# Down-projection operands stored as full-width hi/lo tiles in a new pool, with a per-chunk table of column cuts

A Trainium2 kernel in Tile, reviewed for correctness before it was run.

## The reference

~~~python
import jax, jax.numpy as jnp
from jax import lax
import numpy as np
D_MODEL = 2048
BATCH = 1
SEQ = 512
DEPTH = 1
DEC_BATCH = 8
DEC_SEQ = 1
PAST_LEN = 4096
PAGE_SIZE = 128
MIX_WIDTH = D_MODEL
A_WIDTH = MIX_WIDTH // 2
B_WIDTH = MIX_WIDTH - A_WIDTH
A_HEADS = 8
A_HEAD_DIM = A_WIDTH // A_HEADS
A_CHUNK = 128
B_HEADS = 8
B_KEY_DIM = 128
B_VAL_DIM = B_WIDTH // B_HEADS
B_QF_WIDTH = B_HEADS * B_KEY_DIM
B_CHUNK = 64
D_FF = -(-8 * D_MODEL // (3 * 256)) * 256
IN_WIDTH = 2 * A_WIDTH + 2 * B_QF_WIDTH + 2 * B_WIDTH
SPLITS = [A_WIDTH, 2 * A_WIDTH, 2 * A_WIDTH + B_QF_WIDTH, 2 * A_WIDTH + 2 * B_QF_WIDTH,
          2 * A_WIDTH + 2 * B_QF_WIDTH + B_WIDTH]
EPS = 1e-6
kernel_name = "hybrid_gmlp_hgrn2_decode_step"
def rms_norm(x, g):
    x32 = x.astype(jnp.float32)
    y = x32 * lax.rsqrt(jnp.mean(x32 * x32, axis=-1, keepdims=True) + EPS)
    return (y * g.astype(jnp.float32)).astype(x.dtype)
def layer_norm(x, g, b):
    x32 = x.astype(jnp.float32)
    mu = jnp.mean(x32, axis=-1, keepdims=True)
    xc = x32 - mu
    y = xc * lax.rsqrt(jnp.mean(xc * xc, axis=-1, keepdims=True) + EPS)
    return (y * g.astype(jnp.float32) + b.astype(jnp.float32)).astype(x.dtype)
def chunk_spatial_gating(u, v, w_s, b_s):
    bn, L, _ = v.shape
    pad = (-L) % A_CHUNK
    n = (L + pad) // A_CHUNK
    vp = jnp.pad(v, ((0, 0), (0, pad), (0, 0))).reshape(bn, n, A_CHUNK, A_HEADS, A_HEAD_DIM)
    mask = jnp.tril(jnp.ones((A_CHUNK, A_CHUNK), dtype=bool))
    w = jnp.where(mask, w_s, 0.0).astype(v.dtype)
    s = jnp.einsum('hts,bnshd->bnthd', w, vp) + b_s.T[:, :, None].astype(v.dtype)
    s = s.reshape(bn, n * A_CHUNK, A_WIDTH)[:, :L]
    return u * s
def hgrn2_recurrence(q, z_f, i_in, S0, lb):
    bn, L = q.shape[0], q.shape[1]
    z = z_f.astype(jnp.float32)
    lb = lb.astype(jnp.float32)
    logf = jnp.logaddexp(jnp.log(lb), jnp.log1p(-lb) + jax.nn.log_sigmoid(z))
    k = (1.0 - lb) * jax.nn.sigmoid(-z)
    qf = jax.nn.silu(q.astype(jnp.float32))
    vf = i_in.astype(jnp.float32)
    C = min(B_CHUNK, L)
    pad = (-L) % C
    n = (L + pad) // C
    def to_chunks(a):
        a = jnp.pad(a, ((0, 0), (0, pad), (0, 0), (0, 0)))
        return jnp.moveaxis(a.reshape(bn, n, C, a.shape[2], a.shape[3]), 1, 0)
    qc, lfc, kc, vc = to_chunks(qf), to_chunks(logf), to_chunks(k), to_chunks(vf)
    mask = jnp.tril(jnp.ones((C, C), dtype=bool))[None, :, :, None, None]
    def step(S, inp):
        qb, lfb, kb, vb = inp
        bcum = jnp.cumsum(lfb, axis=1)
        o_inter = jnp.einsum('bthk,bhkv->bthv', qb * jnp.exp(bcum), S)
        diff = bcum[:, :, None] - bcum[:, None, :]
        decay = jnp.exp(jnp.where(mask, diff, -jnp.inf))
        attn = jnp.einsum('bthk,btshk,bshk->btsh', qb, decay, kb)
        o_intra = jnp.einsum('btsh,bshv->bthv', attn, vb)
        blast = bcum[:, -1]
        S_new = jnp.exp(blast)[..., None] * S + jnp.einsum(
            'bshk,bshv->bhkv', kb * jnp.exp(blast[:, None] - bcum), vb)
        return S_new, o_inter + o_intra
    S_fin, o = lax.scan(step, S0.astype(jnp.float32), (qc, lfc, kc, vc))
    o = jnp.moveaxis(o, 0, 1).reshape(bn, n * C, B_HEADS, B_VAL_DIM)[:, :L]
    return o, S_fin
def trunk_layer(x, S0, lb, g_mix_pre, g_mix_post, w_in, ln_g, ln_b, w_s, b_s,
                g_out, w_out, g_ffn_pre, g_ffn_post, w_gate, w_up, w_down):
    bn, L, _ = x.shape
    h = rms_norm(x, g_mix_pre)
    proj = h @ w_in.astype(x.dtype)
    u, v, q, zf, ib, g = jnp.split(proj, SPLITS, axis=-1)
    u = jax.nn.gelu(u, approximate=False)
    v = layer_norm(jax.nn.gelu(v, approximate=False), ln_g, ln_b)
    o_a = chunk_spatial_gating(u, v, w_s, b_s)
    v_rows = v[:, ((L - 1) // A_CHUNK) * A_CHUNK:]
    o_b, S_new = hgrn2_recurrence(q.reshape(bn, L, B_HEADS, B_KEY_DIM),
                                  zf.reshape(bn, L, B_HEADS, B_KEY_DIM),
                                  ib.reshape(bn, L, B_HEADS, B_VAL_DIM), S0, lb)
    o_b = o_b * lax.rsqrt(jnp.mean(o_b * o_b, axis=-1, keepdims=True) + EPS)
    o_b = o_b * g_out.astype(jnp.float32).reshape(B_HEADS, B_VAL_DIM)
    o_b = (o_b.reshape(bn, L, B_WIDTH) * jax.nn.silu(g.astype(jnp.float32))).astype(x.dtype)
    mix = jnp.concatenate([o_a, o_b], axis=-1) @ w_out.astype(x.dtype)
    x = x + rms_norm(mix, g_mix_post)
    h = rms_norm(x, g_ffn_pre)
    f = (jax.nn.silu(h @ w_gate.astype(x.dtype)) * (h @ w_up.astype(x.dtype))) @ w_down.astype(x.dtype)
    x = x + rms_norm(f, g_ffn_post)
    return x, S_new, v_rows
def setup_inputs(seed: int = 0) -> dict:
    key = jax.random.key(seed)
    ks = jax.random.split(key, 20)
    nrm = jax.random.normal
    f32 = jnp.float32
    return {
        "x_prompt": nrm(ks[0], (BATCH, SEQ, D_MODEL), f32),
        "x_sample": nrm(ks[1], (DEC_BATCH, DEC_SEQ, D_MODEL), f32),
        "state_hgrn": nrm(ks[2], (DEPTH, DEC_BATCH, B_HEADS, B_KEY_DIM, B_VAL_DIM), f32),
        "norm_mix_pre": 1.0 + 0.05 * nrm(ks[3], (DEPTH, D_MODEL), f32),
        "norm_mix_post": 1.0 + 0.05 * nrm(ks[4], (DEPTH, D_MODEL), f32),
        "w_in": nrm(ks[5], (DEPTH, D_MODEL, IN_WIDTH), f32) * D_MODEL ** -0.5,
        "ln_v_gain": 1.0 + 0.05 * nrm(ks[6], (DEPTH, A_WIDTH), f32),
        "ln_v_bias": 0.02 * nrm(ks[7], (DEPTH, A_WIDTH), f32),
        "spatial_w": nrm(ks[8], (DEPTH, A_HEADS, A_CHUNK, A_CHUNK), f32) * A_CHUNK ** -0.5,
        "spatial_b": 1.0 + 0.1 * nrm(ks[9], (DEPTH, A_HEADS, A_CHUNK), f32),
        "lb_param": 0.5 * nrm(ks[10], (DEPTH, B_QF_WIDTH), f32),
        "hgrn_out_gain": 1.0 + 0.05 * nrm(ks[11], (DEPTH, B_WIDTH), f32),
        "w_out": nrm(ks[12], (DEPTH, MIX_WIDTH, D_MODEL), f32) * MIX_WIDTH ** -0.5,
        "norm_ffn_pre": 1.0 + 0.05 * nrm(ks[13], (DEPTH, D_MODEL), f32),
        "norm_ffn_post": 1.0 + 0.05 * nrm(ks[14], (DEPTH, D_MODEL), f32),
        "w_gate": nrm(ks[15], (DEPTH, D_MODEL, D_FF), f32) * D_MODEL ** -0.5,
        "w_up": nrm(ks[16], (DEPTH, D_MODEL, D_FF), f32) * D_MODEL ** -0.5,
        "w_down": nrm(ks[17], (DEPTH, D_FF, D_MODEL), f32) * D_FF ** -0.5,
    }
def reference(x_prompt, x_sample, state_hgrn, norm_mix_pre, norm_mix_post, w_in,
              ln_v_gain, ln_v_bias, spatial_w, spatial_b, lb_param, hgrn_out_gain,
              w_out, norm_ffn_pre, norm_ffn_post, w_gate, w_up, w_down):
    lb_cum = jnp.cumsum(jax.nn.softmax(lb_param.astype(jnp.float32), axis=0), axis=0)
    lb_all = (lb_cum - lb_cum[0:1]).reshape(DEPTH, B_HEADS, B_KEY_DIM)
    def run(x, S_in):
        S_out, v_out = [], []
        for l in range(DEPTH):
            x, S_l, v_l = trunk_layer(
                x, S_in[l], lb_all[l], norm_mix_pre[l], norm_mix_post[l], w_in[l],
                ln_v_gain[l], ln_v_bias[l], spatial_w[l], spatial_b[l], hgrn_out_gain[l],
                w_out[l], norm_ffn_pre[l], norm_ffn_post[l], w_gate[l], w_up[l], w_down[l])
            S_out.append(S_l.astype(S_in.dtype))
            v_out.append(v_l)
        return x, jnp.stack(S_out), jnp.stack(v_out)
    S_zero = jnp.zeros((DEPTH, BATCH, B_HEADS, B_KEY_DIM, B_VAL_DIM), state_hgrn.dtype)
    y_prompt, state_hgrn_prompt, state_v_prompt = run(x_prompt, S_zero)
    y_sample, state_hgrn_sample, state_v_sample = run(x_sample, state_hgrn)
    return (y_prompt, y_sample, state_hgrn_prompt, state_hgrn_sample, state_v_prompt, state_v_sample)
_drawn_inputs = setup_inputs
def setup_inputs(seed=0):
    import zlib
    import numpy as np
    out = dict(_drawn_inputs(seed))
    spreads = {}
    factors = {'ln_v_bias': 2.871}
    for name, (base, spread) in spreads.items():
        noise = np.random.default_rng([zlib.crc32(name.encode()), seed]).standard_normal(out[name].shape)
        drawn = base * np.exp(spread * noise) if base else spread * noise
        out[name] = __import__('jax').numpy.asarray(drawn.astype(out[name].dtype))
    for name, factor in factors.items():
        out[name] = (out[name] * factor).astype(out[name].dtype)
    return out
~~~

## The kernel before

This version passed the check below.

~~~python
from contextlib import ExitStack
import concourse.bass as bass
import concourse.tile as tile
from concourse import mybir
from concourse._compat import with_exitstack
F32 = mybir.dt.float32
F32R = mybir.dt.float32r
I32 = mybir.dt.int32
BF16 = mybir.dt.bfloat16
AF = mybir.ActivationFunctionType
ALU = mybir.AluOpType
PSUM = bass.MemoryType.PSUM
P = 128
NP = 512
NS = 8
T = NP + NS
HT = T // 2
D = 2048
KT = D // P
FF = 5632
FT = FF // P
H = 8
EPS = 1e-6
CHUNKS = (4, 8, 8, 8, 8, 8)
NSK = 4
LEVELS = (32, 8, 2)
@with_exitstack
def trunk(ctx: ExitStack, tc: tile.TileContext, a: dict):
    nc = tc.nc
    vec, act, pe, sp = nc.vector, nc.scalar, nc.tensor, nc.sync
    cp = ctx.enter_context(tc.tile_pool(name="cp", bufs=1))
    wp = ctx.enter_context(tc.tile_pool(name="wp", bufs=4, side="right"))
    ap_ = ctx.enter_context(tc.tile_pool(name="ap", bufs=64))
    phc = ExitStack()
    cc = phc.enter_context(tc.tile_pool(name="cc", bufs=16, side="right"))
    st = ctx.enter_context(tc.tile_pool(name="st", bufs=2))
    mm = ctx.enter_context(tc.tile_pool(name="mm", bufs=5, space=PSUM))
    ax = ctx.enter_context(tc.tile_pool(name="ax", bufs=3, space=PSUM))
    def const(name, dt=F32):
        t = cp.tile(list(a[name].shape), dt, name=name)
        sp.dma_start(t, a[name])
        return t
    def bank():
        return ax.tile([P, 512], F32, tag="ax", name="ax")
    def cols(h):
        return slice(h * HT, (h + 1) * HT)
    def part(pool, tag, bufs, dt=F32):
        return pool.tile([P, HT], dt, tag=tag, name=tag, bufs=bufs)
    def full(pool, tag, bufs=1, dt=F32):
        return pool.tile([P, T], dt, tag=tag, name=tag, bufs=bufs)
    queue, ready = [], []
    def want(src, n):
        queue.append(lambda: whole(src, n))
    def raw_piece(src, n, parts=1):
        raw = wp.tile([P, 1024], F32, tag="wr", name="wr", bufs=3)
        w = n // parts
        for i in range(parts):
            sp.dma_start(raw[:, i * w:(i + 1) * w], src[:, i * w:(i + 1) * w])
        return raw
    def whole(src, n):
        return halved(raw_piece(src, n), n)
    def halved(raw, n=1024):
        hi = wp.tile([P, 1024], F32R, tag="wh", name="wh", bufs=4)
        act.copy(hi[:, :n], raw[:, :n])
        lo = wp.tile([P, 1024], F32R, tag="wl", name="wl", bufs=4)
        vec.tensor_tensor(out=lo[:, :n], in0=raw[:, :n], in1=hi[:, :n].bitcast(F32), op=ALU.subtract)
        return hi, lo
    def fetch():
        ready.append(queue.pop(0)())
    def pieces(n, ahead=2):
        while queue and len(ready) < n + ahead:
            fetch()
        return [ready.pop(0) for _ in range(n)]
    def product(ws, xs, h, place=None):
        ps = place() if place else mm.tile([P, 512], F32, tag="mm", name="mm")
        n = len(xs)
        for k, x in enumerate(xs):
            wh, wl = ws[k // 8]
            xh, xl = x[h]
            c = slice((k % 8) * P, (k % 8) * P + P)
            pe.matmul(ps[:, :HT], lhsT=wh[:, c], rhs=xh, start=(k == 0), stop=False)
            pe.matmul(ps[:, :HT], lhsT=wh[:, c], rhs=xl, start=False, stop=False)
            pe.matmul(ps[:, :HT], lhsT=wl[:, c], rhs=xh, start=False, stop=(k == n - 1))
        return ps[:, :HT]
    def split(x, pool, tag, bufs, scale=None):
        hi = part(pool, tag, bufs, F32R)
        lo = part(pool, tag, bufs, F32R)
        if scale is None:
            act.copy(hi, x)
            vec.tensor_tensor(out=lo, in0=x, in1=hi.bitcast(F32), op=ALU.subtract)
        else:
            act.mul(hi, x, scale)
            vec.scalar_tensor_tensor(out=lo, in0=x, scalar=scale, in1=hi.bitcast(F32), op0=ALU.mult, op1=ALU.subtract)
        return hi, lo
    def log_exp():
        tc.keep_in_program_order(act.preload_act_table_set("natural_log_exp_and_others"))
    def inv_rms(sq, n, tag="rr", load=True):
        m = part(st, "rm", 2)
        r = part(st, tag, 2)
        b = part(st, "sq", 3)
        ps = bank()
        pe.matmul(ps[:, :HT], lhsT=ones, rhs=sq, start=True, stop=True)
        if load:
            log_exp()
        vec.tensor_scalar(out=m, in0=ps[:, :HT], scalar1=1.0 / n, scalar2=EPS, op0=ALU.mult, op1=ALU.add)
        act.activation(r, m, AF.Ln)
        act.activation(r, r, AF.Exp, scale=-0.5)
        vec.scalar_tensor_tensor(out=b, in0=r, scalar=-0.5, in1=m, op0=ALU.mult, op1=ALU.mult)
        vec.tensor_tensor(out=b, in0=b, in1=r, op=ALU.mult)
        vec.scalar_tensor_tensor(out=r, in0=b, scalar=1.5, in1=r, op0=ALU.add, op1=ALU.mult)
        return r
    def add_square(acc, x, first):
        if first:
            act.square(acc, x)
            return
        s = part(st, "sq", 3)
        act.square(s, x)
        vec.tensor_tensor(out=acc, in0=acc, in1=s, op=ALU.add)
    for m in range(2, 48):
        for j in range(2):
            want(a["w_in"][m, j], 1024)
    vecs = const("vecs")
    g1, gp, g2, gf = (vecs[:, 16 * i:16 * i + 16] for i in range(4))
    lng, lnb, hog, lbp = (vecs[:, 64 + 8 * i:72 + 8 * i] for i in range(4))
    ones = cp.tile([P, P], F32, name="ones")
    vec.memset(ones, 1.0)
    log_exp()
    ph0 = ExitStack()
    xp = ph0.enter_context(tc.tile_pool(name="xp", bufs=16))
    x0, w0 = [], [[], []]
    for i in range(KT):
        x0.append(full(xp, "x0", 16))
        if i == 0:
            sp.dma_start(x0[i], a["xT"][i])
        if i % 4 == 0:
            c = slice((i % 8) * P, (i % 8 + 4) * P)
            for m in range(2):
                if i % 8 == 0:
                    w0[m].append(wp.tile([P, 1024], F32, tag="wr", name="wr", bufs=3))
                sp.dma_start(w0[m][-1][:, c], a["w_in"][m, i // 8][:, c])
        if i:
            sp.dma_start(x0[i], a["xT"][i])
    sqs = []
    def square(i):
        sqs.append(full(cc, "C", 16))
        ins = act.square(sqs[i], x0[i])
        if i:
            vec.tensor_tensor(out=sqs[0], in0=sqs[0], in1=sqs[i], op=ALU.add)
        return ins
    X = []
    first = [mm.tile([P, 512], F32, tag="mm", name="mm") for _ in range(4)]
    W = [[], []]
    for k in range(KT):
        X.append([split(x0[k][:, cols(h)], ap_, "A", 64, g1[:, k:k + 1]) for h in range(2)])
        for m in range(2):
            if k % 8 == 0:
                W[m].append([wp.tile([P, 1024], F32R, tag=t, name=t) for t in ("wh", "wl")])
            hi, lo = W[m][-1]
            raw = w0[m][k // 8]
            if k % 4 == 0:
                for o, n in ((0, 1), (1, 3)) if k == 0 else ((k % 8, 4),):
                    c = slice(o * P, (o + n) * P)
                    act.copy(hi[:, c], raw[:, c])
                    vec.tensor_tensor(out=lo[:, c], in0=raw[:, c], in1=hi[:, c].bitcast(F32), op=ALU.subtract)
            c = slice((k % 8) * P, (k % 8 + 1) * P)
            for h in range(2):
                ps = first[2 * m + h][:, :HT]
                xh, xl = X[k][h]
                pe.matmul(ps, lhsT=hi[:, c], rhs=xh, start=(k == 0), stop=False)
                pe.matmul(ps, lhsT=lo[:, c], rhs=xh, start=False, stop=False)
                pe.matmul(ps, lhsT=hi[:, c], rhs=xl, start=False, stop=(k == KT - 1))
        if k < 3:
            square(k)
    fetch()
    while len(sqs) < KT:
        tc.keep_in_program_order(square(len(sqs)))
    acc = [sqs[0][:, cols(h)] for h in range(2)]
    first = [ps[:, :HT] for ps in first]
    ph0.close()
    ident = const("ident")
    keep = cp.tile([P, NP], BF16, name="keep")
    vec.memset(keep, 1.0)
    vec.memset(keep.rearrange("p (n t) -> p n t", t=32)[:, :, 0:1], 0.0)
    masks = {h: const(f"mask{h}", I32) for h in LEVELS[1:]}
    mone = const("mask1", I32)
    mdiag = const("mdiag", I32)
    w00 = cp.tile([P, H], F32, name="w00")
    sp.dma_start(w00, a["spatial_wT"][0, :, 0].partition_broadcast(P))
    lb = cp.tile([P, H], F32, name="lb")
    oml = cp.tile([P, H], F32, name="oml")
    le, lr = cp.tile([P, H], F32, name="le"), cp.tile([P, H], F32, name="lr")
    vec.tensor_tensor(out=le, in0=lbp, in1=lbp, op=ALU.subtract)
    act.activation(le, le, AF.Exp)
    vec.reciprocal(lr, le)
    vec.tensor_tensor(out=le, in0=le, in1=lr, op=ALU.mult)
    vec.tensor_tensor(out=lb, in0=le, in1=le, op=ALU.subtract)
    vec.tensor_scalar(out=oml, in0=lb, scalar1=-1.0, scalar2=1.0, op0=ALU.mult, op1=ALU.add)
    behind = []
    def step():
        for g in list(behind):
            if next(g, StopIteration) is StopIteration:
                behind.remove(g)
    ws = pieces(2)
    first += [product(ws, X, 0), product(ws, X, 1, bank)]
    ph1 = ExitStack()
    hp = ph1.enter_context(tc.tile_pool(name="hp", bufs=1))
    rstd = [None, None]
    V = []
    O = [None] * 16
    def project(tag, early=()):
        z = full(hp, tag)
        ws = None
        for h in range(2):
            if first:
                ps = first.pop(0)
            else:
                ws = ws or pieces(2)
                ps = product(ws, X, h, bank if h in early else None)
            if rstd[h] is None:
                rstd[h] = inv_rms(acc[h], D, "rstd", load=False)
            vec.tensor_tensor(out=z[:, cols(h)], in0=ps, in1=rstd[h], op=ALU.mult)
            if h == 0:
                step()
        return z
    vsum = [part(st, "acc", 2) for _ in range(2)]
    def layer_norm():
        yield
        mu = full(hp, "sg")
        for h in range(2):
            ps = bank()
            pe.matmul(ps[:, :HT], lhsT=ones, rhs=vsum[h], start=True, stop=True)
            vec.tensor_scalar(out=mu[:, cols(h)], in0=ps[:, :HT], scalar1=1.0 / 1024, scalar2=None, op0=ALU.mult)
        for i in range(8):
            vec.tensor_tensor(out=V[i], in0=V[i], in1=mu, op=ALU.subtract)
        yield
        sq = [part(st, "acc", 2) for _ in range(2)]
        for i in range(8):
            for h in range(2):
                add_square(sq[h], V[i][:, cols(h)], i == 0)
            if i % 2:
                yield
        yield
        r = [inv_rms(sq[h], 1024) for h in range(2)]
        yield
        for i in range(8):
            for h in range(2):
                vec.tensor_tensor(out=V[i][:, cols(h)], in0=V[i][:, cols(h)], in1=r[h], op=ALU.mult)
            vec.tensor_scalar(out=V[i], in0=V[i], scalar1=lng[:, i:i + 1], scalar2=lnb[:, i:i + 1], op0=ALU.mult, op1=ALU.add)
            sp.dma_start(a["o_v"][i], V[i][:, 384:T])
            if i % 2:
                yield
        for i in range(8):
            wst = hp.tile([P, P], F32, tag="wst", name="wst", bufs=2)
            sp.dma_start(wst, a["spatial_wT"][:, i])
            nc.gpsimd.affine_select(out=wst, in_=wst, pattern=[[1, P]], compare_op=ALU.is_ge, fill=0.0, base=0, channel_multiplier=-1)
            bias = hp.tile([P, 1, P], F32, tag="bias", name="bias", bufs=2)
            sp.dma_start(bias[:, 0], a["spatial_b"][i].partition_broadcast(P))
            pt = bank()
            for c in range(4):
                pe.transpose(pt[:, c * P:(c + 1) * P], V[i][:, c * P:(c + 1) * P], ident)
            vt = hp.tile([P, 512], F32, tag="kx", name="kx", bufs=2)
            act.copy(vt, pt)
            yield
            yield
            ps = bank()
            for c in range(4):
                pe.matmul(ps[:, c * P:(c + 1) * P], lhsT=vt[:, c * P:(c + 1) * P], rhs=wst, start=True, stop=True)
            vec.tensor_tensor(out=c4(V[i]), in0=ps.rearrange("p (c t) -> p c t", c=4), in1=bias.to_broadcast([P, 4, P]), op=ALU.add)
            vec.tensor_scalar(out=V[i][:, NP:], in0=V[i][:, NP:], scalar1=w00[:, i:i + 1], scalar2=bias[:, 0, 0:1],
                              op0=ALU.mult, op1=ALU.add)
            yield
    def c4(t):
        return t[:, :NP].rearrange("p (c t) -> p c t", c=4)
    def head(h, w):
        z = w["z"]
        s = full(hp, "sg")
        k = full(hp, "k")
        act.activation(s, z, AF.Abs)
        act.activation(s, s, AF.Sigmoid)
        act.activation(k, z, AF.Sigmoid, scale=-1.0)
        e = full(hp, "e")
        vec.tensor_scalar(out=e, in0=z, scalar1=-1.0, scalar2=80.0, op0=ALU.mult, op1=ALU.min)
        log_exp()
        act.activation(s, s, AF.Ln)
        act.activation(e, e, AF.Exp)
        act.activation(e, e, AF.Ln, scale=lb[:, h:h + 1], bias=1.0)
        vec.scalar_tensor_tensor(out=z, in0=z, scalar=0.0, in1=s, op0=ALU.min, op1=ALU.add)
        vec.tensor_tensor(out=z, in0=z, in1=e, op=ALU.add)
        vec.tensor_scalar(out=k, in0=k, scalar1=oml[:, h:h + 1], scalar2=None, op0=ALU.mult)
        yield
        b32 = hp.tile([P, NP], F32, tag="b32", name="b32")
        vec.tensor_tensor_scan(out=b32, data0=keep, data1=z[:, :NP], initial=0.0, op0=ALU.mult, op1=ALU.add)
        b = hp.tile([P, NP], F32, tag="b", name="b")
        pre = hp.tile([P, 4, 4, 1], F32, tag="pre", name="pre")
        b4 = b32.rearrange("p (c j t) -> p c j t", c=4, j=4)
        ends = b4[:, :, :, 31:32]
        vec.memset(pre[:, :, 0:1], 0.0)
        vec.tensor_copy(pre[:, :, 1:2], ends[:, :, 0:1])
        for j in (1, 2):
            vec.tensor_tensor(out=pre[:, :, j + 1:j + 2], in0=pre[:, :, j:j + 1], in1=ends[:, :, j:j + 1], op=ALU.add)
        vec.tensor_tensor(out=b.rearrange("p (c j t) -> p c j t", c=4, j=4), in0=b4, in1=pre.to_broadcast([P, 4, 4, 32]), op=ALU.add)
        last = c4(b)[:, :, P - 1:P]
        dec = hp.tile([P, 4, 1], F32, tag="dec", name="dec")
        act.activation(dec, last, AF.Exp)
        kh = hp.tile([P, NP], F32, tag="kh", name="kh")
        vec.tensor_tensor(out=c4(kh), in0=last.to_broadcast([P, 4, P]), in1=c4(b), op=ALU.subtract)
        act.activation(kh, kh, AF.Exp)
        vec.tensor_tensor(out=kh, in0=kh, in1=k[:, :NP], op=ALU.mult)
        pk = hp.tile([P, 3, NS], F32, tag="pk", name="pk")
        act.activation(pk[:, 0], z[:, NP:], AF.Exp)
        vec.tensor_copy(pk[:, 1], k[:, NP:])
        yield
        q = w["q"]
        sg = full(hp, "sg")
        act.activation(sg, q, AF.Sigmoid)
        vec.tensor_tensor(out=q, in0=q, in1=sg, op=ALU.mult)
        vec.tensor_copy(pk[:, 2], q[:, NP:])
        qh = hp.tile([P, NP], F32, tag="qh", name="qh")
        log_exp()
        act.activation(qh, b, AF.Exp)
        vec.tensor_tensor(out=qh, in0=qh, in1=q[:, :NP], op=ALU.mult)
        def level(hh):
            t = hp.tile([P, 4, 192], F32, tag="qx", name="qx", bufs=2)
            if hh == 1:
                odd = t[:, :, 0:64].rearrange("p c (g t) -> p c g t", t=1)
                act.activation(odd, z[:, :NP].rearrange("p (c g t) -> p c g t", c=4, t=2)[:, :, :, 1:2], AF.Exp)
                vec.tensor_tensor(out=odd, in0=odd, in1=q[:, :NP].rearrange("p (c g t) -> p c g t", c=4, t=2)[:, :, :, 1:2],
                                  op=ALU.mult)
                act.copy(t[:, :, 64:192], c4(q))
                return k, t
            src = b if hh == 32 else b32
            kx = hp.tile([P, NP], F32, tag="kx", name="kx", bufs=2)
            v = src.rearrange("p (n t) -> p n t", t=hh)
            vec.tensor_tensor(out=kx.rearrange("p (n t) -> p n t", t=hh), in0=v[:, :, hh - 1:hh].to_broadcast([P, NP // hh, hh]),
                              in1=v, op=ALU.subtract)
            act.activation(kx, kx, AF.Exp)
            g = 32 // hh
            v = src.rearrange("p (c g t) -> p c g t", c=4, t=4 * hh)
            qv = q[:, :NP].rearrange("p (c g t) -> p c g t", c=4, t=4 * hh)
            sec = []
            off = 0
            for j in range(3):
                n = (3 - j) * hh
                o = t[:, :, off:off + g * n].rearrange("p c (g t) -> p c g t", t=n)
                off += g * n
                sec.append((o, qv[:, :, :, (j + 1) * hh:]))
                vec.tensor_tensor(out=o, in0=v[:, :, :, (j + 1) * hh:],
                                  in1=v[:, :, :, (j + 1) * hh - 1:(j + 1) * hh].to_broadcast([P, 4, g, n]), op=ALU.subtract)
            act.activation(t, t, AF.Exp)
            vec.tensor_tensor(out=kx, in0=kx, in1=k[:, :NP], op=ALU.mult)
            for o, qq in sec:
                vec.tensor_tensor(out=o, in0=o, in1=qq, op=ALU.mult)
            return kx, t
        def scores(hh, kk, qq):
            for c2 in range(2):
                pl = bank()
                for c in range(2):
                    cg = 2 * c2 + c
                    pe.matmul(pl[:, c * 192:(c + 1) * 192], lhsT=kk[:, cg * P:(cg + 1) * P], rhs=qq[:, cg], start=True, stop=True)
                pv = pl[:, :384].rearrange("p (c t) -> p c t", c=2)
                Av = A[:, 2 * c2:2 * c2 + 2]
                off = 0
                for j in range(3):
                    n = (3 - j) * hh
                    if hh == 32:
                        act.copy(Av[32 * j:32 * j + 32, :, (j + 1) * 32:], pv[32 * j:32 * j + 32, :, off:off + n])
                        off += n
                    elif hh > 1:
                        g = 32 // hh
                        for c in range(2):
                            vec.copy_predicated(out=Av[:, c].rearrange("p (g t) -> p g t", g=g)[:, :, (j + 1) * hh:],
                                                mask=masks[hh][:, j * g:(j + 1) * g].unsqueeze(2).to_broadcast([P, g, n]),
                                                data=pv[:, c, off:off + g * n].rearrange("p (g t) -> p g t", t=n))
                        off += g * n
                    elif j < 2:
                        vec.copy_predicated(out=Av[:, j].rearrange("p (g t) -> p g t", t=2)[:, :, 1:2],
                                            mask=mone.unsqueeze(2), data=pv[:, j, 0:64].unsqueeze(2))
                        vec.copy_predicated(out=Av[:, j], mask=mdiag, data=pv[:, j, 64:192])
        lv32 = level(32)
        yield
        pt = bank()
        for c in range(4):
            pe.transpose(pt[:, c * P:(c + 1) * P], kh[:, c * P:(c + 1) * P], ident)
        kht = hp.tile([P, 4, P], F32, tag="kht", name="kht")
        act.copy(kht, pt.rearrange("p (c v) -> p c v", c=4))
        A = hp.tile([P, 4, P], F32, tag="A", name="A")
        nc.gpsimd.memset(A, 0.0)
        lv8 = level(8)
        yield
        ib = w["ib"]
        yield
        scores(32, *lv32)
        lv2 = level(2)
        yield
        scores(8, *lv8)
        lv1 = level(1)
        yield
        pt = bank()
        for c in range(4):
            pe.transpose(pt[:, c * P:(c + 1) * P], ib[:, c * P:(c + 1) * P], ident)
        ibt = hp.tile([P, 4, P], F32, tag="ibt", name="ibt")
        act.copy(ibt, pt.rearrange("p (c v) -> p c v", c=4))
        pp = bank()
        pe.transpose(pp[:24, :P], pk.rearrange("p a b -> p (a b)"), ident)
        rows = hp.tile([24, P], F32, tag="rows", name="rows")
        act.copy(rows, pp[:24, :P])
        scr = tc.dram_tile([24, P], F32, name=f"scr{h}")
        sp.dma_start(scr, rows)
        ob = full(cc, "C", 16)
        O[8 + h] = ob
        def samples():
            n = 2
            for i in range(0, NS, n):
                bc = hp.tile([P, 3, n * P], F32, tag="bc", name="bc")
                rows_ = scr.rearrange("(a b) k -> a (b k)", a=3)[:, i * P:(i + n) * P]
                sp.dma_start(bc, rows_.partition_broadcast(P))
                S = hp.tile([P, n * P], F32, tag="S", name="S", bufs=2)
                sp.dma_start(S, a["state"][h][:, i * P:(i + n) * P])
                yield
                vec.tensor_tensor(out=S, in0=S, in1=bc[:, 0], op=ALU.mult)
                for b_ in range(n):
                    c = slice(b_ * P, (b_ + 1) * P)
                    t = NP + i + b_
                    vec.scalar_tensor_tensor(out=S[:, c], in0=bc[:, 1, c], scalar=ib[:, t:t + 1], in1=S[:, c],
                                             op0=ALU.mult, op1=ALU.add)
                sp.dma_start(a["o_ss"][h][:, i * P:(i + n) * P], S)
                vec.tensor_tensor(out=bc[:, 0], in0=S, in1=bc[:, 2], op=ALU.mult)
                vec.tensor_reduce(out=ob[:, NP + i:NP + i + n].unsqueeze(2), in_=bc[:, 0].rearrange("p (b k) -> p b k", b=n),
                                  op=ALU.add, axis=mybir.AxisListType.X)
            yield
        sg_ = samples()
        next(sg_)
        yield
        scores(2, *lv2)
        next(sg_)
        yield
        scores(1, *lv1)
        next(sg_)
        yield
        pd = bank()
        for c in range(4):
            pe.matmul(pd[:, c * P:(c + 1) * P], lhsT=kht[:, c], rhs=ibt[:, c], start=True, stop=True)
        Sc = hp.tile([P, 4, P], F32, tag="Sc", name="Sc")
        act.copy(Sc[:, 0], pd[:, 0:P])
        for c in range(1, 4):
            vec.scalar_tensor_tensor(out=Sc[:, c], in0=Sc[:, c - 1], scalar=dec[:, c], in1=pd[:, c * P:(c + 1) * P],
                                     op0=ALU.mult, op1=ALU.add)
        sp.dma_start(a["o_sp"][h], Sc[:, 3])
        next(sg_)
        yield
        next(sg_)
        po = bank()
        for c in range(4):
            pe.matmul(po[:, c * P:(c + 1) * P], lhsT=ibt[:, c], rhs=A[:, c], start=True, stop=(c == 0))
            if c:
                pe.matmul(po[:, c * P:(c + 1) * P], lhsT=Sc[:, c - 1], rhs=qh[:, c * P:(c + 1) * P], start=False, stop=True)
        act.copy(ob[:, :NP], po)
        yield
        sq = full(hp, "e")
        act.square(sq, ob)
        yield
        for i in range(2):
            r = inv_rms(sq[:, cols(i)], P, load=False)
            vec.tensor_tensor(out=ob[:, cols(i)], in0=ob[:, cols(i)], in1=r, op=ALU.mult)
            vec.scalar_tensor_tensor(out=ob[:, cols(i)], in0=ob[:, cols(i)], scalar=hog[:, h:h + 1], in1=w["g"][:, cols(i)],
                                     op0=ALU.mult, op1=ALU.mult)
    for i in range(8):
        z = project("z", (0,) if i == 3 else ())
        v = full(cc, "C", 16)
        act.activation(v, z, AF.Gelu)
        for h in range(2):
            if i == 1:
                vec.tensor_tensor(out=vsum[h], in0=V[0][:, cols(h)], in1=v[:, cols(h)], op=ALU.add)
            elif i:
                vec.tensor_tensor(out=vsum[h], in0=vsum[h], in1=v[:, cols(h)], op=ALU.add)
        V.append(v)
        step()
    behind.append(layer_norm())
    for h in range(8):
        w = {}
        w["z"] = project("z")
        gen = head(h, w)
        step()
        next(gen)
        behind.append(gen)
        w["q"] = project("q")
        step()
        w["ib"] = project("ib")
        step()
        gz = project("g")
        sg = full(hp, "sg")
        act.activation(sg, gz, AF.Sigmoid)
        vec.tensor_tensor(out=gz, in0=gz, in1=sg, op=ALU.mult)
        w["g"] = gz
        step()
    for i in range(8):
        z = project("z")
        act.activation(z, z, AF.Gelu)
        vec.tensor_tensor(out=V[i], in0=V[i], in1=z, op=ALU.mult)
        O[i] = V[i]
        step()
    assert not behind
    ph1.close()
    for h in range(2):
        for m in range(16):
            for j in range(2):
                want(a["w_out"][m, j], 1024)
    for _ in range(2):
        for i in range(NSK):
            for nm in ("w_gate", "w_up"):
                for j in range(2):
                    want(a[nm][i, j], 1024)
    order = list(range(8, 16)) + list(range(8))
    OS = [[None, None] for _ in order]
    for h in range(2):
        for n, i in enumerate(order):
            OS[n][h] = split(O[i][:, cols(h)], ap_, "A", 64)
    ph2 = ExitStack()
    tp = ph2.enter_context(tc.tile_pool(name="tp", bufs=48))
    ph3 = ExitStack()
    xp = ph3.enter_context(tc.tile_pool(name="xp2", bufs=4))
    x1d = tc.dram_tile([16, 2, P, HT], F32, name="x1d")
    fd = tc.dram_tile([FT, P, T], F32, name="fd")
    M = [None] * 16
    X = [[None, None] for _ in range(16)]
    acc = [part(st, "acc", 2) for _ in range(2)]
    acc1 = [part(st, "acc1", 2) for _ in range(2)]
    def residual(h):
        with tc.high_priority(4000):
            r = inv_rms(acc[h], D, load=False)
        yield
        c = cols(h)
        for i in range(16):
            x = part(xp, "xs", 4)
            m = M[i][:, c]
            sp.dma_start(x, a["xT"][i][:, c])
            vec.tensor_tensor(out=m, in0=m, in1=r, op=ALU.mult)
            vec.tensor_tensor(out=m, in0=m, in1=x, op=ALU.add)
            sp.dma_start(x1d[i, h], m)
            add_square(acc1[h], m, i == 0)
            if i % 2:
                yield
        r = inv_rms(acc1[h], D, "rstd", load=False)
        yield
        for i in range(16):
            m = M[i][:, c]
            vec.scalar_tensor_tensor(out=m, in0=m, scalar=g2[:, i:i + 1], in1=r, op0=ALU.mult, op1=ALU.mult)
            X[i][h] = split(m, ap_, "A", 64)
            if i % 2:
                yield
    for h in range(2):
        for m in range(16):
            ps = product(pieces(2), OS, h)
            if h == 0:
                M[m] = full(cc, "C", 16)
                if m == 4:
                    log_exp()
            s = part(st, "sq", 3)
            act.square(s if m else acc[h], ps)
            act.mul(M[m][:, cols(h)], ps, gp[:, m:m + 1])
            if m:
                vec.tensor_tensor(out=acc[h], in0=acc[h], in1=s, op=ALU.add)
            if h:
                step()
                step()
        behind.append(residual(h))
    while len(behind) > 1:
        step()
    def gated(g, u, i, h):
        t = part(xp, "t", 4)
        silu = act.activation(t, g, AF.Silu)
        if i == 0 and h == 0:
            tc.keep_in_program_order(silu)
        vec.tensor_tensor(out=t, in0=u, in1=t, op=ALU.mult)
        sp.dma_start(fd[i][:, cols(h)], t)
    T1, T2, T3, T4 = ([None] * 8 for _ in range(4))
    def combine():
        c0, c1 = cols(0), cols(1)
        for k in range(8):
            lo, hi = M[k], M[k + 8]
            vec.tensor_tensor(out=lo[:, c0], in0=lo[:, c1], in1=lo[:, c0], op=ALU.subtract)
            T1[k] = split(lo[:, c0], tp, "T", 48)
            nc.gpsimd.tensor_tensor(out=lo[:, c1], in0=hi[:, c1], in1=lo[:, c1], op=ALU.subtract)
            vec.tensor_tensor(out=hi[:, c1], in0=hi[:, c1], in1=lo[:, c0], op=ALU.subtract)
            T2[k] = split(hi[:, c1], tp, "T", 48)
            nc.gpsimd.tensor_tensor(out=hi[:, c0], in0=hi[:, c1], in1=hi[:, c0], op=ALU.subtract)
            T3[k] = split(lo[:, c1], tp, "T", 48)
            yield
    for i in range(NSK):
        g = product(pieces(2), X, 0)
        for _ in range(3):
            step()
        u = product(pieces(2), X, 0)
        for _ in range(3):
            step()
        gated(g, u, i, 0)
    while behind:
        step()
    behind.append(combine())
    for i in range(NSK):
        g = product(pieces(2), X, 1)
        step()
        last = i == NSK - 1
        u = product(pieces(2, 0 if last else 2), X, 1)
        step()
        gated(g, u, i, 1)
    while behind:
        step()
    B11, B21, B22 = [x[0] for x in X[:8]], [x[0] for x in X[8:]], [x[1] for x in X[8:]]
    X = None
    for k in range(8):
        T4[k] = split(M[k + 8][:, cols(0)], ap_, "A", 64)
    ph3.close()
    phc.close()
    M = None
    ph4 = ExitStack()
    gp_ = ph4.enter_context(tc.tile_pool(name="gp", bufs=8, side="right", reuse_waits="tile"))
    wx = ph4.enter_context(tc.tile_pool(name="wx", bufs=4, side="right", reuse_waits="tile"))
    def quarters(w, i, first):
        raws = {}
        def load(q, src, pool, bufs):
            pool, bufs = (wp, 3) if first else (pool, bufs)
            raws[q] = pool.tile([P, 1024], F32, tag="wr", name="wr", bufs=bufs)
            sp.dma_start(raws[q], src)
        def m1():
            load("11", w[i, 0], wx, 4)
            load("21", w[i + 1, 0], wx, 4)
            load("22", w[i + 1, 1], wp, 3)
            return halved(raws["11"], 1024)
        def m6():
            s1 = raws["s1"] = wp.tile([P, 1024], F32, tag="wh", name="ws", bufs=4)
            vec.tensor_tensor(out=s1, in0=raws["21"], in1=raws["22"], op=ALU.add)
            s2 = raws["s2"] = wp.tile([P, 1024], F32, tag="wl", name="ws", bufs=4)
            vec.tensor_tensor(out=s2, in0=s1, in1=raws["11"], op=ALU.subtract)
            nc.gpsimd.tensor_tensor(out=raws["21"], in0=raws["11"], in1=raws["21"], op=ALU.subtract)
            load("12", w[i, 1], wp, 3)
            return halved(s2, 1024)
        def m5():
            nc.gpsimd.tensor_tensor(out=raws["s2"], in0=raws["12"], in1=raws["s2"], op=ALU.subtract)
            return halved(raws["s1"], 1024)
        return [m1, m6, m5, lambda: halved(raws["12"], 1024), lambda: halved(raws["21"], 1024),
                lambda: halved(raws["s2"], 1024), lambda: halved(raws["22"], 1024)]
    def term(ps, xs, start):
        (wh, wl), = pieces(1)
        for k, (xh, xl) in enumerate(xs):
            c = slice(k * P, k * P + P)
            pe.matmul(ps, lhsT=wh[:, c], rhs=xh, start=(start and k == 0), stop=False, skip_group_check=not start)
            pe.matmul(ps, lhsT=wh[:, c], rhs=xl, start=False, stop=False, skip_group_check=not start)
            pe.matmul(ps, lhsT=wl[:, c], rhs=xh, start=False, stop=(k == len(xs) - 1), skip_group_check=not start)
    def bank_m():
        return mm.tile([P, 512], F32, tag="mm", name="mm")[:, :HT]
    c0, c1 = cols(0), cols(1)
    def seven(gate):
        m, u, y1, y2 = (full(gp_, "G", 8) for _ in range(4))
        pa, pb, pc = bank_m(), bank_m(), bank_m()
        term(pa, B11, True)
        act.copy(m[:, c0], pa)
        term(pb, T2, True)
        vec.tensor_tensor(out=u[:, c0], in0=pb, in1=m[:, c0], op=ALU.add)
        term(pc, T1, True)
        act.copy(m[:, c1], pc)
        term(pa, B21, False)
        if gate is None:
            act.activation(y1[:, c0], pa, AF.Silu)
        else:
            vec.tensor_tensor(out=y1[:, c0], in0=pa, in1=gate[0][:, c0], op=ALU.mult)
        pe_ = bank()[:, :HT]
        term(pe_, T3, True)
        vec.tensor_tensor(out=u[:, c1], in0=pe_, in1=u[:, c0], op=ALU.add)
        term(pc, B22, False)
        vec.tensor_tensor(out=y1[:, c1], in0=pc, in1=u[:, c0], op=ALU.add)
        vec.tensor_tensor(out=y2[:, c1], in0=u[:, c1], in1=m[:, c1], op=ALU.add)
        pd = bank()[:, :HT]
        if gate is None:
            act.activation(y1[:, c1], y1[:, c1], AF.Silu)
        else:
            vec.tensor_tensor(out=y1[:, c1], in0=y1[:, c1], in1=gate[0][:, c1], op=ALU.mult)
        term(pd, T4, True)
        vec.tensor_tensor(out=y2[:, c0], in0=u[:, c1], in1=pd, op=ALU.subtract)
        if gate is None:
            act.activation(y2, y2, AF.Silu)
        else:
            vec.tensor_tensor(out=y2, in0=y2, in1=gate[1], op=ALU.mult)
        return y1, y2
    for i in range(NSK, FT, 2):
        for nm in ("w_gate", "w_up"):
            queue.extend(quarters(a[nm], i, i == NSK and nm == "w_gate"))
    for n in (0, 1, 2, 3, 4, 5, 5):
        for m in range(16):
            want(a["w_down"][n - 1, m] if n else a["w_head"][m], 1024 if n else 512)
    F = []
    def load_f(i):
        f = full(gp_, "G", 8)
        sp.dma_start(f, fd[i])
        return [split(f[:, cols(h)], ap_, "A", 64) for h in range(2)]
    for i in range(NSK, FT, 2):
        gate = seven(None)
        for j, f in enumerate(seven(gate)):
            sp.dma_start(fd[i + j], f)
    for i in range(CHUNKS[0]):
        F.append(load_f(i))
    ph2.close()
    yp = ctx.enter_context(tc.tile_pool(name="yp", bufs=16, reuse_waits="tile"))
    Y = [None] * 16
    def down(ws, m, h, c):
        ps = product(ws, F, h)
        if Y[m] is None:
            Y[m] = full(yp, "Y", 16)
        if c == 0:
            act.copy(Y[m][:, cols(h)], ps)
        else:
            vec.tensor_tensor(out=Y[m][:, cols(h)], in0=ps, in1=Y[m][:, cols(h)], op=ALU.add)
    done = CHUNKS[0]
    for c in range(len(CHUNKS) - 1):
        G = []
        for m in range(16):
            ws = pieces(1)
            for h in range(2):
                down(ws, m, h, c)
            if m % 2:
                G.append(load_f(done))
                done += 1
        F = G
    def finish_half(h):
        xs = []
        for i in range(16):
            xs.append(part(ap_, "A", 64))
            sp.dma_start(xs[i], x1d[i, h])
        yield
        with tc.high_priority(4000):
            r = inv_rms(acc[h], D, load=False)
        sums = []
        def add(i):
            ps = bank() if i % 7 in (0, 3) else mm.tile([P, 512], F32, tag="mm", name="mm")
            sums.append(ps[:, :HT])
            pe.matmul(sums[i], lhsT=ident, rhs=xs[i], start=True, stop=False)
        for i in range(7 if h else 0):
            add(i)
        yield
        c = cols(h)
        for i in range(16):
            y = Y[i][:, c]
            o = Y[i & ~1][:, cols(i % 2)] if h else xs[i]
            vec.tensor_tensor(out=y, in0=y, in1=r, op=ALU.mult)
            if i < len(sums):
                pe.matmul(sums[i], lhsT=ident, rhs=y, start=False, stop=True)
                act.copy(o, sums[i])
                if i + 7 < 9:
                    add(i + 7)
            else:
                vec.tensor_tensor(out=o, in0=y, in1=xs[i], op=ALU.add)
            if h == 0:
                sp.dma_start(a["o_y"][i, h], o)
            elif i % 2:
                sp.dma_start(a["o_y"][i - 1:i + 1, h].rearrange("i p t -> p i t"), Y[i - 1].rearrange("p (i t) -> p i t", i=2))
            yield
    acc = [part(st, "acc", 2) for _ in range(2)]
    ends = [finish_half(h) for h in range(2)]
    log_exp()
    for h in range(2):
        next(ends[h])
        for m in range(16):
            down(pieces(1), m, h, 5)
            y = Y[m][:, cols(h)]
            add_square(acc[h], y, m == 0)
            act.mul(y, y, gf[:, m:m + 1])
            step()
        while behind:
            step()
        behind.append(ends[h])
    while behind:
        step()
    ph4.close()
def layouts(x_prompt, x_sample, state_hgrn, norm_mix_pre, norm_mix_post, w_in, ln_v_gain, ln_v_bias, spatial_w,
            spatial_b, lb_param, hgrn_out_gain, w_out, norm_ffn_pre, norm_ffn_post, w_gate, w_up, w_down):
    import numpy as np
    c = np.ascontiguousarray
    def tiles(w, kt):
        k, n = w.shape
        return c(w.reshape(k // (kt * P), kt, P, n // P, P).transpose(3, 0, 2, 1, 4)).reshape(n // P, k // (kt * P), P, kt * P)
    x = np.concatenate([x_prompt[0], x_sample[:, 0]], axis=0)
    arrays = {"xT": c(x.T).reshape(KT, P, T)}
    def cols(v):
        return v[0].reshape(-1, P).T
    arrays["vecs"] = c(np.concatenate([cols(v) for v in (norm_mix_pre, norm_mix_post, norm_ffn_pre, norm_ffn_post, ln_v_gain,
                                                        ln_v_bias, hgrn_out_gain, lb_param)], axis=1))
    wi = tiles(w_in[0], 8)
    order = list(range(8, 16))
    for h in range(8):
        order += [24 + h, 16 + h, 32 + h, 40 + h]
    order += list(range(8))
    arrays["w_in"] = c(wi[order])
    wo = w_out[0]
    arrays["w_out"] = tiles(np.concatenate([wo[1024:], wo[:1024]], axis=0), 8)
    arrays["w_gate"] = tiles(w_gate[0], 8)
    arrays["w_up"] = tiles(w_up[0], 8)
    wd = w_down[0]
    arrays["w_head"] = c(tiles(wd[:512], 4)[:, 0])
    arrays["w_down"] = c(tiles(wd[512:], 8).transpose(1, 0, 2, 3))
    arrays["spatial_wT"] = c(spatial_w[0].transpose(2, 0, 1))
    arrays["spatial_b"] = c(spatial_b[0])
    arrays["state"] = c(state_hgrn[0].transpose(1, 3, 0, 2)).reshape(H, P, NS * P)
    s = np.arange(P)
    arrays["ident"] = np.eye(P, dtype=np.float32)
    for hh in LEVELS[1:]:
        g = 32 // hh
        m = np.zeros((P, 3, g), np.int32)
        for j in range(3):
            m[s, j, s // (4 * hh)] = (s % (4 * hh)) // hh == j
        arrays[f"mask{hh}"] = m.reshape(P, 3 * g)
    m = np.zeros((P, 64), np.int32)
    m[s, s // 2] = s % 2 == 0
    arrays["mask1"] = m
    arrays["mdiag"] = np.eye(P, dtype=np.int32)
    return arrays
OUTS = {"o_y": (16, 2, P, HT), "o_v": (8, P, 136), "o_sp": (H, P, P), "o_ss": (H, P, NS * P)}
def finish(r):
    import numpy as np
    c = np.ascontiguousarray
    y = c(r["o_y"].transpose(1, 3, 0, 2)).reshape(T, D)
    v = c(r["o_v"].reshape(1024, 136).T)
    return (c(y[None, :NP]), c(y[NP:, None]), c(r["o_sp"])[None, None],
            c(r["o_ss"].reshape(H, P, NS, P).transpose(2, 0, 3, 1))[None],
            c(v[:P])[None, None], c(v[P:])[None, :, None])
def kernel(**inputs):
    import numpy as np
    import concourse.bacc as bacc
    from concourse.bass_utils import run_bass_kernel_spmd
    nc = bacc.Bacc("TRN2", target_bir_lowering=False, num_devices=1, dynamic_dma_scratch_size=2048)
    arrays = layouts(**{n: np.asarray(v) for n, v in inputs.items()})
    aps = {n: nc.dram_tensor(n, v.shape, mybir.dt.from_np(v.dtype), kind="ExternalInput").ap() for n, v in arrays.items()}
    for n, s in OUTS.items():
        aps[n] = nc.dram_tensor(n, s, F32, kind="ExternalOutput").ap()
    with tile.TileContext(nc) as tc:
        trunk(tc, aps)
    return finish(run_bass_kernel_spmd(nc, [arrays], core_ids=[0]).results[0])
~~~

## The change

The down projection used to hold each FFN activation tile as four half-width float32r pieces, all in the pool that also served the earlier phases. The new version closes that pool after the gate and up products and opens `fp`, which keeps one full-width hi tile and one full-width lo tile per FFN block. A table `CUTS` then chooses, for each of the six chunks, how the 520 token columns are divided between the two matmul passes, and whether a gap moves the second half to a 64-byte multiple within its tile. The final residual loads take their tiles from the same pool.

~~~diff
--- before.py
+++ after.py
@@ -22,19 +22,21 @@
 H = 8
 EPS = 1e-6
 CHUNKS = (4, 8, 8, 8, 8, 8)
 NSK = 4
+CUTS = ((260, False), (256, False), (260, True), (512, False), (384, False), (260, False))
 LEVELS = (32, 8, 2)
 @with_exitstack
 def trunk(ctx: ExitStack, tc: tile.TileContext, a: dict):
     nc = tc.nc
     vec, act, pe, sp = nc.vector, nc.scalar, nc.tensor, nc.sync
     cp = ctx.enter_context(tc.tile_pool(name="cp", bufs=1))
     wp = ctx.enter_context(tc.tile_pool(name="wp", bufs=4, side="right"))
-    ap_ = ctx.enter_context(tc.tile_pool(name="ap", bufs=64))
+    st = ctx.enter_context(tc.tile_pool(name="st", bufs=2))
+    pha = ExitStack()
+    ap_ = pha.enter_context(tc.tile_pool(name="ap", bufs=64))
     phc = ExitStack()
     cc = phc.enter_context(tc.tile_pool(name="cc", bufs=16, side="right"))
-    st = ctx.enter_context(tc.tile_pool(name="st", bufs=2))
     mm = ctx.enter_context(tc.tile_pool(name="mm", bufs=5, space=PSUM))
     ax = ctx.enter_context(tc.tile_pool(name="ax", bufs=3, space=PSUM))
     def const(name, dt=F32):
         t = cp.tile(list(a[name].shape), dt, name=name)
@@ -688,44 +690,66 @@
     for n in (0, 1, 2, 3, 4, 5, 5):
         for m in range(16):
             want(a["w_down"][n - 1, m] if n else a["w_head"][m], 1024 if n else 512)
     F = []
-    def load_f(i):
-        f = full(gp_, "G", 8)
-        sp.dma_start(f, fd[i])
-        return [split(f[:, cols(h)], ap_, "A", 64) for h in range(2)]
     for i in range(NSK, FT, 2):
         gate = seven(None)
         for j, f in enumerate(seven(gate)):
             sp.dma_start(fd[i + j], f)
-    for i in range(CHUNKS[0]):
-        F.append(load_f(i))
     ph2.close()
+    pha.close()
+    fp = ctx.enter_context(tc.tile_pool(name="fp", bufs=32, reuse_waits="tile"))
     yp = ctx.enter_context(tc.tile_pool(name="yp", bufs=16, reuse_waits="tile"))
     Y = [None] * 16
+    def load_f(i, c):
+        cut, gap = CUTS[c]
+        f = full(gp_, "G", 8)
+        sp.dma_start(f, fd[i])
+        hi, lo = (fp.tile([P, T + 24], F32R, tag="F", name="F", bufs=32) for _ in range(2))
+        if gap:
+            def two(t):
+                return t[:, :T + 24].rearrange("p (h t) -> p h t", h=2)[:, :, :HT]
+            f2 = f.rearrange("p (h t) -> p h t", h=2)
+            act.copy(two(hi), f2)
+            vec.tensor_tensor(out=two(lo), in0=f2, in1=two(hi).bitcast(F32), op=ALU.subtract)
+            return [(hi[:, o:o + HT], lo[:, o:o + HT]) for o in (0, HT + 12)]
+        act.copy(hi[:, :T], f)
+        vec.tensor_tensor(out=lo[:, :T], in0=f, in1=hi[:, :T].bitcast(F32), op=ALU.subtract)
+        return [(hi[:, x], lo[:, x]) for x in (slice(0, cut), slice(cut, T))]
     def down(ws, m, h, c):
-        ps = product(ws, F, h)
+        cut, gap = CUTS[c]
+        x = (slice(0, cut), slice(cut, T))[h]
+        (wh, wl), = ws
+        ps = mm.tile([P, 512], F32, tag="mm", name="mm")[:, :x.stop - x.start]
+        for k, f in enumerate(F):
+            fh, fl = f[h]
+            w = slice(k * P, k * P + P)
+            pe.matmul(ps, lhsT=wh[:, w], rhs=fh, start=(k == 0), stop=False)
+            pe.matmul(ps, lhsT=wh[:, w], rhs=fl, start=False, stop=False)
+            pe.matmul(ps, lhsT=wl[:, w], rhs=fh, start=False, stop=(k == len(F) - 1))
         if Y[m] is None:
             Y[m] = full(yp, "Y", 16)
         if c == 0:
-            act.copy(Y[m][:, cols(h)], ps)
+            act.copy(Y[m][:, x], ps)
         else:
-            vec.tensor_tensor(out=Y[m][:, cols(h)], in0=ps, in1=Y[m][:, cols(h)], op=ALU.add)
+            vec.tensor_tensor(out=Y[m][:, x], in0=ps, in1=Y[m][:, x], op=ALU.add)
+    for i in range(CHUNKS[0]):
+        F.append(load_f(i, 0))
     done = CHUNKS[0]
     for c in range(len(CHUNKS) - 1):
         G = []
         for m in range(16):
             ws = pieces(1)
             for h in range(2):
                 down(ws, m, h, c)
             if m % 2:
-                G.append(load_f(done))
+                G.append(load_f(done, c + 1))
                 done += 1
         F = G
     def finish_half(h):
         xs = []
         for i in range(16):
-            xs.append(part(ap_, "A", 64))
+            xs.append(part(fp, "F", 32))
             sp.dma_start(xs[i], x1d[i, h])
         yield
         with tc.high_priority(4000):
             r = inv_rms(acc[h], D, load=False)
~~~

## The check

The check is the build for the chip, then a run in the instruction-level simulator with its race detector on. The run must end, and the outputs must be finite and agree with the reference within bounds. The ways it can end:

A. it passes
B. a data race: two accesses to the same memory (SBUF, PSUM or DRAM) that nothing orders, a PSUM bank conflict among them
C. a semaphore race: a wait that different increments can meet, or an increment or clear that is not ordered with a wait and can change what the wait sees
D. deadlock or hang: instructions wait on each other for ever, whether the build finds the cycle, the simulator stops, or the run times out
E. NaN or inf turns up in an output or on the way
F. wrong values: finite, but they differ from the reference by more than the check allows
G. a read of memory that was never written or still holds another tile's data, or an access out of bounds
H. the build refuses the kernel: no space, an operand or instruction that the hardware rules do not allow, or a check of the builder such as low-precision accumulation
I. the chip stops the program with an error

## The review, before the run

**Slots of tag `F` (highest risk).** There are 32 slots and each `load_f` takes two.
- Chunk 0 holds 8, and every later chunk holds 16. The current `F` plus the growing `G` therefore peaks at 32, which fits.
- At the end, chunk 5 holds 16, `xs` of half 0 needs 16 and `xs` of half 1 needs 16 more. That is 48 against 32; the old pool held 32 + 32 = 64 exactly.
- Half 0's `xs` take the slots of chunk 4, whose matmuls are all earlier in the program.
- Half 1's `xs` must wait for half 0's `xs` or for chunk 5. The first are freed by `sp.dma_start(a["o_y"][i, h], o)` in `ends[0]`, which needs only `Y[:, cols(0)]`, `acc[0]` and its own `xs`. The second are freed by chunk 5 matmuls, which need weights, their own operands in `F` and an `mm` slot, but no half 1 `xs`.
- Neither release depends on half 1's `xs`, whose first reader is emitted after `ends[0]` has drained.
- The blocked `xs` loads precede later weight loads on `sp`. A cycle would need that queue fixed in program order, but the scheduler lets other ready work pass a write that waits for a slot.

**Pool order and space.**
- `st` now opens before `ap`, so the left stack is cp, st, ap, tp. `ph2.close()` followed by `pha.close()` pops it from the top.
- No use of `ap_` remains after the close: `load_f` and `finish_half` both moved to `fp`, and the `T4` splits come earlier.
- Final phase per partition: cp about 3.7 KB, st 13.7 KB, fp 32 × 2176 = 69.6 KB, yp 33.3 KB, wp 45.1 KB, gp 16.6 KB, wx 16.4 KB. The total is about 198 KB, below earlier phases of the same kernel that already built.

**Reuse of `ap` and `tp` memory.** `fp` has `reuse_waits="tile"`, as `yp` already did. The last readers of `B11`…`T4` are matmuls in `seven`, ahead of every `fp` reader on the PE. The larger tiles come first; the smaller `xs` tiles come last.

**Cuts and indices.**
- `F` for chunk c is loaded with `CUTS[c]`: `load_f(i, 0)` for the first chunk, `load_f(done, c + 1)` for the rest. `down` uses the same entry.
- Widths are 260/260, 256/264, 260/260, 512/8, 384/136 and 260/260, each pair summing to 520, so every `Y` column receives every chunk.
- Chunk 5 uses 260, so `add_square` and `act.mul` on `cols(h)` read finished columns.

**Gap layout.** `two` views 544 columns as 2 × 272 and keeps 260 of each, writing 0–259 and 272–531. The returned slices start at 0 and `HT + 12` = 272 and read exactly those columns. The unwritten gap is never read. Without the gap, `hi[:, :T]` and `lo[:, :T]` cover all that is read.

**PSUM.** The widest output is 512 fp32 columns, exactly one bank. The Trainium skill's "TensorE: Matmul & The Clock Gate" gives 512 as the moving limit for all dtypes. Each output is a single group in its own `mm` tile, opened by `start=(k == 0)` and closed at `len(F) - 1`.

**Weights.** Chunk 0 has four entries and 512 valid weight columns; the others have eight and 1024. `(wh, wl), = ws` matches `pieces(1)`.

**Dtypes.** Both float32r operands are still written by instructions whose output is F32R. The new form is `two(hi).bitcast(F32)` on a strided 3-D view; the element size is unchanged and the last step is one. Starts such as byte 1040 are element-aligned.

**Ordering and numerics.** `fd` and `x1d` remain tracked DRAM tiles. `Y` slices overlap across chunks (260 against 256), and overlap tracking orders the ScalarE write before the VectorE add. The three-product arithmetic per element is unchanged.

**Least trust:** the 48-for-32 demand on tag `F` at the end. It costs waiting but closes no cycle.

A 0.89, B 0.01, C 0.01, D 0.03, E 0.005, F 0.01, G 0.01, H 0.03, I 0.005

Forecast: A

## The result

The version passed the check. It also gave the right result on a Trainium2 chip.

## Which parts matter

Each of these was run through the same check:

- the change without its part at lines 692 to 695 (from `def load_f(i):`) of the kernel before: passed the check

## Why

**Tag `F` at the end.** This is the tightest place. Each `load_f` takes two of 32 slots: chunk 0 holds 8, every later chunk 16, and the largest overlap of `F` and `G` is 16 + 16 = 32. Chunk 5's operands take the slots left by chunk 3. Half 0's sixteen `xs` take chunk 4's, whose `down` calls all come earlier in the code.

Half 1's `xs` are the waiters. `next(ends[1])` stands before the second pass over chunk 5 and before most of `finish_half(0)`. The holders' releases stand later in the code: the stores `sp.dma_start(a["o_y"][i, h], o)` of half 0, and the last chunk 5 matmuls of half 1.

It holds because no release needs a half 1 `xs`. Half 0's stores need `Y` columns 0 to 259, `acc[0]` and their own `xs`; the matmuls need weights, whose loads follow half 1's `xs` loads on `sp` in the code but may be scheduled past a load that waits for a slot. The first readers of half 1's `xs` follow `while behind: step()`, so `ends[0]` is complete in code order by then. A half 1 `add(i)` moved ahead of that drain would be the slip to fear, since it could make a holder wait on the waiter (not run).

**Cut table against operands.** `G.append(load_f(done, c + 1))` builds the slices with the entry that `down(ws, m, h, c)` reads on the next trip. Passing `c` would give slices of one width and an output of another, such as 260 against 256 for chunk 1 (not run).

**The last cut.** Chunk 5 is followed at once by `add_square(acc[h], y, m == 0)` and `act.mul(y, y, gf[:, m:m + 1])` on `Y[m][:, cols(h)]`, which is 260 columns wide. Its table entry is 260, so pass 0 completes exactly those columns. With 256 there, columns 256 to 259 would be squared and scaled before their last addend came, and wrong values would follow (not run).

**The gap.** `two` keeps 260 of each 272, so columns 0 to 259 and 272 to 531 are written. The returned slices start at 0 and `HT + 12` = 272 and have width `HT`. A start of `HT` would read the 12 unwritten columns (not run).

**PSUM.** Each pass opens its own `mm` tile with `start=(k == 0)`. The widest is 512 fp32 columns, which the Trainium skill's "PSUM — Partial Sum Buffer" gives as one bank. A table entry of 516 would exceed it.

**Column coverage.** `slice(0, cut)` and `slice(cut, T)` cover all 520 columns in every chunk. Chunk 0 writes `Y` by `act.copy` in halves of 260, and chunk 1 adds in halves of 256 and 264, so its second add spans both copies. Tile's overlap tracking orders them.

**Pools and space.** `st` now opens before `ap`, so after `ph2.close()` the pool `ap` is the top of its side and `pha.close()` can free it. No code after that uses `ap_`. The final phase takes about 198 KB per partition. The phase with `ap`, `tp`, `gp` and `wx` open takes about 214 KB by the same count, and the earlier kernel built with it.

**What the runs decide.** The whole change passed and was right on the chip. The run that keeps the old `load_f` also passed, but the new definition rebinds the name before the first call, so the old one is dead code there. That run adds nothing to the whole change's run about the new pool, the cuts or the gap. No run isolates the slot count, the pool order or `reuse_waits="tile"`, and none shows whether the cuts save time.

## On a chip

The chip run gave the right result, so the float32r products at widths 8 to 512 and the shifted starts agree on silicon in the run reported. A simulator pass alone would leave open the real timing of DMAs and slot waits, and whether the uneven cuts gain any speed; nothing shown measures either. This rests on the reported chip result and the code.

## The review in hindsight

The forecast was right. The deciding step was counting tag `F` to "48 against 32" and then asking what each release needs: "Neither release depends on half 1's `xs`, whose first reader is emitted after `ends[0]` has drained." That turns a shortage of slots into a wait instead of a cycle, and the order of `next(ends[h])`, `step()` and `while behind` confirms it.

The check that chunk 5's cut is 260 also mattered, because it is the one table entry tied to code outside `load_f` and `down`. Inside `load_f`, the gapped branch ignores `cut`, so chunk 2's entry must be 260 as well.

One step is thin. For `reuse_waits="tile"` the review says "as `yp` already did". That is a fair precedent for opening a pool over freed memory, but `yp` gives 16 tiles to 16 slots and never rotates. `gp_`, whose tag `G` cycles through 8 slots, is the closer precedent for a rotating pool. Neither mixes tile sizes under one tag as `fp` does with `xs`, and the review passes over that with "the smaller `xs` tiles come last".

## What to carry to other kernels

When a pool is replaced by one with fewer slots, count the demand at the end of the kernel as well as in the steady loop. If demand exceeds slots, list what each release needs and check that none of it needs the waiting tiles, or is held behind them in a queue or by the slot order of another tag. When column splits vary by pass, check that the producer and consumer use the same entry, and that the last split agrees with the code that reads the finished columns.
